# A change to a kernel

A Trainium2 kernel in Tile. Each change is traced through the code before it is run; then its result is given, and at the end why.

## The inputs

From the reference program:

~~~python
D_MODEL = 1024
BATCH = 1
SEQ = 2048
DEPTH = 1
PLE_DIM = 256
GM_HEADS = 8
GM_HEAD_DIM = 64
GM_WIDTH = GM_HEADS * GM_HEAD_DIM
GM_CHUNK = 128
ML_HEADS = 4
ML_HEAD_DIM = 128
ML_WIDTH = ML_HEADS * ML_HEAD_DIM
ML_CHUNK = 128
QK_CONV = 4
FFN_CONV = 3
D_FF = 2816
D_MIX = GM_WIDTH + ML_WIDTH
IN_COLS = 2 * GM_WIDTH + 4 * ML_WIDTH + 2 * ML_HEADS
EPS = 1e-6
kernel_name = "hymba_style_gmlp_mlstm_hybrid"
_first_inputs = setup_inputs
_narrow_inputs = setup_inputs
~~~

The reference program's inputs, by name, type and shape:

~~~text
x: float32 [1, 2048, 1024]
p: float32 [1, 1, 2048, 256]
g_mix: float32 [1, 1024]
w_in: float32 [1, 1024, 3080]
gm_ln_g: float32 [1, 512]
gm_ln_b: float32 [1, 512]
gm_ws: float32 [1, 8, 128, 128]
gm_bs: float32 [1, 8, 128]
ml_conv_w: float32 [1, 4, 1024]
ml_conv_b: float32 [1, 1024]
ml_b_i: float32 [1, 4]
ml_b_f: float32 [1, 4]
ml_norm_g: float32 [1, 512]
w_out: float32 [1, 1024, 1024]
g_ffn: float32 [1, 1024]
w_up: float32 [1, 1024, 5632]
ffn_conv_w: float32 [1, 3, 5632]
ffn_conv_b: float32 [1, 5632]
w_down: float32 [1, 2816, 1024]
g_ple: float32 [1, 1024]
w_ple_gate: float32 [1, 1024, 1024]
w_ple: float32 [1, 256, 1024]
g_final: float32 [1024]
~~~

## The kernel

This version passes the check below. Parts that the changes do not touch are left out, as marked.

~~~python
from contextlib import ExitStack
import numpy as np
import concourse.bass as bass
import concourse.tile as tile
from concourse import mybir
from concourse._compat import with_exitstack
F32 = mybir.dt.float32
F32R = mybir.dt.float32r
AF = mybir.ActivationFunctionType
ALU = mybir.AluOpType
PSUM = bass.MemoryType.PSUM
P = 128
SEQ = 2048
D = 1024
KD = D // P
TB = 512
NB = SEQ // TB
TH = 1024
NH = SEQ // TH
DFF = 2816
NJ = DFF // P
NHEAD = 4
DH = 128
# ... lines 24 to 30 stand in the diff
C_FW, C_FB = 72, 204
C_LNG, C_LNB, C_NG, C_GB = 248, 252, 256, 260
NCOL = 268
@with_exitstack
def trunk_kernel(ctx: ExitStack, tc: tile.TileContext, xT, pT, w_u, w_qk, w_v0, w_v1,
                 w_out, w_up, w_down, w_pg, w_pe, cols, bsB, wsT, out):
    nc = tc.nc
# ... lines 38 to 44 stand in the diff
    hpool = mx.enter_context(tc.tile_pool(name="hpool", bufs=2))
    xpool = mx.enter_context(tc.tile_pool(name="xpool", bufs=2))
    pacc = mx.enter_context(tc.tile_pool(name="pacc", bufs=5, space=PSUM))
    pm = mx.enter_context(tc.tile_pool(name="pm", bufs=3, space=PSUM))
# ... lines 49 to 59 stand in the diff
        lo = hpool.tile([P, KD, TB], F32R, tag="hl", name=nm + "l")
# ... lines 61 to 67 stand in the diff
    def c1(i):
        return col[:, i:i + 1]
    warm = const.tile([P, 1], F32, name="warm")
    V.memset(warm, 0.0)
    A.activation(warm, warm, AF.Copy)
    ones = const.tile([P, P], F32, name="ones")
    G.memset(ones, 1.0)
    ident = const.tile([P, P], F32, name="ident")
    G.affine_select(ident, ones, [[1, P]], ALU.is_equal, 0.0, base=0, channel_multiplier=-1)
    tri = const.tile([P, P], F32, name="tri")
    G.affine_select(tri, ones, [[1, P]], ALU.is_ge, 0.0, base=0, channel_multiplier=-1)
# ... lines 79 to 81 left out
    G.memset(mhalf, -0.5)
    one = const.tile([P, 1], F32, name="one")
    G.memset(one, 1.0)
    def wsplit(src, n, eng=None, leng=None):
        st = wpool.tile([P, 1024], F32, tag="wst", name="wst")
        DMA.dma_start(st[:, :n], src)
        hi = wpool.tile([P, 1024], F32R, tag="whi", name="whi")
        if eng is None:
            A.activation(hi[:, :n], st[:, :n], AF.Copy)
# ... lines 91 to 97 stand in the diff
        if late:
            for i, (wh, wl, mh, ml) in enumerate(pairs):
                PE.matmul(ps, wh, mh, start=(i == 0), stop=False)
                PE.matmul(ps, wh, ml, start=False, stop=False)
            for i, (wh, wl, mh, ml) in enumerate(pairs):
                PE.matmul(ps, wl, mh, start=False, stop=(i == n - 1))
            return
        for i, (wh, wl, mh, ml) in enumerate(pairs):
# ... lines 106 to 108 left out
    def wide(ps, w, h, order=range(KD), late=True):
        mm3(ps, [(w[0][:, k * 128:(k + 1) * 128], w[1][:, k * 128:(k + 1) * 128], h[0][:, k, :], h[1][:, k, :])
                 for k in order], late)
    class SumSq:
        def __init__(self, pool, tag, bufs, eng, n=TB):
            self.pool, self.tag, self.bufs, self.eng, self.n, self.a = pool, tag, bufs, eng, n, None
        def t(self, nm, dt=F32):
            return self.pool.tile([P, self.n], dt, tag=self.tag, name=nm, bufs=self.bufs)
        def add(self, x):
            s = self.t("sq")
            A.activation(s, x, AF.Square)
            if self.a is not None:
                self.eng.tensor_tensor(s, self.a, s, ALU.add)
            self.a = s
        def st1(self):
            self.sh = self.t("sh", F32R)
            V.tensor_copy(self.sh, self.a)
            self.sl = self.t("sl", F32R)
            V.tensor_tensor(self.sl, self.a, self.sh.bitcast(F32), ALU.subtract)
        def st2(self):
            self.st2a(rpool.tile([P, CPB], F32, tag="nr", name="nr")[:, :self.n // 128])
            self.st2b()
        def st2a(self, r):
            mp = pmt()[:, :self.n]
            nt = self.n // 128
            PE.matmul(mp, onesr, self.sh, start=True, stop=False)
            PE.matmul(mp, onesr, self.sl, start=False, stop=True)
            junk = self.t("junk")
            for c in range(nt):
                V.scalar_tensor_tensor(junk[:, c * 128:(c + 1) * 128], mp[:, c * 128:(c + 1) * 128], 1.0, ident, ALU.mult, ALU.mult,
                                       accum_out=r[:, c:c + 1])
            V.tensor_scalar(r, r, 1.0 / D, EPS, ALU.mult, ALU.add)
            G.tensor_tensor(r, r, mhalf[:, :nt], ALU.pow)
            self.r = r
        def st2b(self):
            r, nt = self.r, self.n // 128
            self.dg = [self.t("dg", F32R), self.t("dg", F32R)]
            rh = rpool.tile([P, CPB], F32R, tag="nrh", name="nrh")[:, :nt]
            V.tensor_copy(rh, r)
            rl = rpool.tile([P, CPB], F32R, tag="nrl", name="nrl")[:, :nt]
            V.tensor_tensor(rl, r, rh.bitcast(F32), ALU.subtract)
            idb = ident.rearrange("p (o t) -> p o t", o=1).broadcast_to([P, nt, 128])
            for v, dg in zip((rh, rl), self.dg):
                V.tensor_tensor(dg.rearrange("p (c t) -> p c t", t=128), idb,
                                v.bitcast(F32).rearrange("p (c o) -> p c o", o=1).broadcast_to([P, nt, 128]),
                                ALU.mult)
        def st3(self):
            bp = pmt()[:, :self.n]
            PE.matmul(bp, onesr, self.dg[0], start=True, stop=False)
            PE.matmul(bp, onesr, self.dg[1], start=False, stop=True)
            self.rB = rpool.tile([P, TB], F32, tag="rB", name="rB")[:, :self.n]
            A.activation(self.rB, bp, AF.Copy)
    def ysplit(x, gcol, k, h):
        A.activation(h[0][:, k, :], x, AF.Copy, scale=c1(gcol + k))
        V.scalar_tensor_tensor(h[1][:, k, :], x, c1(gcol + k), h[0][:, k, :].bitcast(F32), ALU.mult, ALU.subtract)
    def stream(src, fn):
        for k in range(0, KD, 2):
            xs = xpool.tile([P, 2, TB], F32, tag="xs", name="xs")
# ... lines 167 to 172 stand in the diff
        sm = mx.enter_context(tc.tile_pool(name="msmall", bufs=2))
        def tt(nm, dt=F32):
            return tp.tile([P, TB], dt, tag="t", name=nm, bufs=NT)
        def mssq():
            return SumSq(tp, "t", NT, V)
        h = hpair("h")
        nq = mssq()
        for k0, k1 in ((0, 1), (1, 2), (2, 4), (4, 6), (6, 8)):
            xs = xpool.tile([P, 2, TB], F32, tag="xs", name="xs")
            DMA.dma_start(xs[:, 0:k1 - k0, :], xT[0, :, k0:k1, :])
            for k in range(k0, k1):
                ysplit(xs[:, k - k0, :], C_GMIX, k, h)
                nq.add(xs[:, k - k0, :])
            if k0 == 0:
                w_first = wsplit(w_v0[0], 2 * GW[0], V, V)
        nq.st1()
        ws = big.tile([P, 8, 128], F32, name="ws")
        bias = big.tile([P, 4, 128], F32, name="bias")
        def gmlp_setup():
            DMA.dma_start(ws, wsT)
            G.affine_select(ws, ws, [[0, 8], [1, 128]], ALU.is_ge, 0.0, base=0, channel_multiplier=-1)
            bs_t = tt("bst")
            DMA.dma_start(bs_t, bsB)
# ... lines 196 to 208 left out
        late = tt("late")[:, 0:P]
# ... lines 210 to 236 left out
        for b in range(NB):
# ... lines 238 to 241 left out
            raw = b == 0
            def rc(t):
                return nq.r[:, t:t + 1] if raw else 1.0
            def tok_group(g, hooks=()):
                n = GW[g]
                hooks = dict(hooks)
# ... lines 248 to 276 left out
            rB = nq.rB
# ... lines 278 to 289 left out
            ex = sm.tile([P, 4, CPB, 4], F32, tag="ex", name="ex")
# ... lines 291 to 308 left out
            def chain3():
                mrh = tp.tile([P, CPB, 129], F32R, tag="mrh", name="mrh", bufs=1)
                mrl = tp.tile([P, CPB, 129], F32R, tag="mrl", name="mrl", bufs=1)
                V.tensor_copy(mrh, mr)
                V.tensor_tensor(mrl, mr, mrh.bitcast(F32), ALU.subtract)
# ... lines 314 to 325 left out
                for hd in range(NHEAD):
# ... lines 327 to 331 left out
                              start=False, stop=True)
                    V.tensor_copy(mend[:, 1, :, hd], mbv[:, :, 127])
                    for c in range(CPB):
                        A.activation(wD[hd][:, c, :], mbv[:, c, :], AF.Exp, scale=-1.0, bias=gc[:, c, hd:hd + 1])
                V.tensor_tensor(ex[:, 1], gc, mend[:, 1], ALU.subtract)
                V.tensor_tensor(ex[:, 2], mend[:, 0], mend[:, 1], ALU.subtract)
                V.tensor_tensor(ex[:, 3], mend[:, 0], mcs, ALU.subtract)
# ... lines 339 to 345 stand in the diff
            ps = tok_group(1, {0: [chain1], 1: [chain2], 2: [chain3]} | ({3: [pend[0].st2]} if b else {}))
            for t in range(CPB):
                evac(gv[:, t, 0:256], ps[t][:, 128:384], t)
                evac(vm1[:, t, 3, 0:128], ps[t][:, 0:128], t)
            ps = tok_group(2, ({2: [nx.st2]} if b + 1 < NB else {}) | ({1: [pend[0].st3]} if b else {}))
            mu = sm.tile([P, CPB, 2], F32, tag="mu", name="mu")
            for t in range(CPB):
# ... lines 353 to 360 left out
            V.tensor_scalar(lrs, mu[:, :, 1], EPS, None, ALU.add)
            G.tensor_tensor(lrs, lrs, mhalf, ALU.pow)
            for t in range(CPB):
                V.tensor_scalar(gv[:, t, :], gv[:, t, :], mu[:, t, 0:1], lrs[:, t:t + 1], ALU.subtract, ALU.mult)
# ... lines 365 to 382 left out
            def qk_tile(j, between=None):
                w = wsplit(w_qk[j], 1024)
                ps = acc()
                got = None
                if between is None:
                    wide(ps, w, h)
                else:
                    got = between(parts(ps, w, h))
                u = tp.tile([P, TB + 3], F32, tag="ub", name="ub")
# ... lines 392 to 507 left out
            def out_first(d):
                w = wsplit(w_out[d], 1024)
                ps = acc()
                def some(ks):
                    for k in ks:
                        c = slice(k * 128, (k + 1) * 128)
# ... lines 514 to 517 left out
            first = [out_first(d) for d in range(2)]
            f0, f1 = first[0][1], first[1][1]
# ... lines 520 to 522 left out
            for _, f in first:
                f((7,))
            if b + 1 < NB:
                hn = hpair("h")
                def split(k, x):
                    f = tt("hf")
                    V.scalar_tensor_tensor(f, x, c1(C_GMIX + k), nx.rB, ALU.mult, ALU.mult)
# ... lines 530 to 536 stand in the diff
                else:
                    w = wsplit(w_out[d], 1024)
                    ps = acc()
                    wide(ps, w, cat, (4, 5, 6, 0, 1, 2, 3, 7))
                xr = tp.tile([P, TB], F32, tag="xr", name="xr")
# ... lines 542 to 879 stand in the diff
                V.tensor_tensor(gs, gs, pp, ALU.mult)
                V.tensor_tensor(x, x, gs, ALU.add)
                f = self.fins[si]
                f.add(x)
                if len(self.segs) > 1:
                    tc.keep_in_program_order(A.activation(x, x, AF.Copy, scale=c1(C_GFIN + d)))
                if d == KD - 1:
# ... lines 887 to 893 stand in the diff
                    for si, (lo, hi) in enumerate(segs):
# ... lines 895 to 904 stand in the diff
                        last.append((d, si, ps))
                        while len(last) > lag and t > 1:
                            self.out_tile(*last.pop(0))
                        if len(segs) > 1 and (d, si) == (KD - 2, 1):
                            self.fins[0].st2()
                for o in last:
                    self.out_tile(*o)
                return self.fins
        def emit_out(o, fin):
            for k in range(KD):
                x = o.x[k]
                V.scalar_tensor_tensor(x, x, c1(C_GFIN + k), fin.rB, ALU.mult, ALU.mult)
                DMA.dma_start(out[o.i, :, k, :], x)
        def emit_half(o, fin, lo, hi, pool):
            for k in (pool + tuple(k for k in range(KD) if k not in pool)):
# ... lines 920 to 938 stand in the diff
                hooks[1] = [fin.st2]
                hooks[3] = [fin.st3, done]
            if b + 1 < NB:
                hooks.setdefault(4, []).append(n3[b + 1].st2b)
                hooks.setdefault(5, []).extend([n3[b + 1].st3, ple[b + 1].start_p, lambda b=b: ple[b + 1].start(range(4))])
                fin, = ple[b].run(hooks)
                ple[b + 1].start(range(4, KD))
                continue
            cut = (0, TB // 2, TB)
            fa, fb = ple[b].run(hooks, cut)
            fa.st3()
            fb.st2()
            emit_half(ple[b], fa, 0, TB // 2, (0, 4))
            fb.st3()
            emit_half(ple[b], fb, TB // 2, TB, (2,))
def _pack(x, p, g_mix, w_in, gm_ln_g, gm_ln_b, gm_ws, gm_bs, ml_conv_w, ml_conv_b, ml_b_i, ml_b_f, ml_norm_g,
          w_out, g_ffn, w_up, ffn_conv_w, ffn_conv_b, w_down, g_ple, w_ple_gate, w_ple, g_final):
    A_ = np.asarray
    def tiles(w):
        k, n = w.shape
        return w.reshape(k // P, P, n // P, P).transpose(2, 1, 0, 3).reshape(n // P, P, (k // P) * P)
    def pc(v):
        return A_(v).reshape(-1, P).T
    x, p, w_in = A_(x)[0], A_(p)[0, 0], A_(w_in)[0]
    xT = x.reshape(NB, TB, KD, P).transpose(0, 3, 2, 1)
    pT = p.reshape(NB, TB, 2, P).transpose(0, 3, 2, 1)
    wu, wv, wqk = w_in[:, 0:512], w_in[:, 512:1024], w_in[:, 1024:2048]
    wvm, wo, wg = w_in[:, 2048:2560], w_in[:, 2560:3072], w_in[:, 3072:3080]
# ... lines 967 to 978 left out
    d = dict(xT=xT, pT=pT, w_u=tiles(wu), w_qk=tiles(wqk), w_v0=v0, w_v1=v1, w_out=tiles(A_(w_out)[0]),
             w_up=tiles(A_(w_up)[0]), w_down=A_(w_down)[0].reshape(NJ, P, D), w_pg=tiles(A_(w_ple_gate)[0]),
             w_pe=A_(w_ple)[0].reshape(2, P, D), cols=cols, bsB=bsB, wsT=wsT)
# ... lines 982 to 995 left out
~~~

## The check

Each version is built for the chip and then run in the instruction-level simulator with its race detector on. The run must end, and the outputs must be finite and agree with the reference within bounds. A version can fail by a data race, a semaphore race, a deadlock, NaN or inf, wrong values, a read of memory that it has not written, or a refusal by the build. The simulator fills memory that was never written with NaN and refuses most reads of bytes that still belong to an earlier tile. Tile gives a tile its slot at its first write; tiles of one tag take their slots in the order in which the code first writes them, while other ready work may be reordered; a deadlock over slots is found when the kernel is built.

## Change 1, to the kernel above

~~~diff
--- before.py
+++ after.py
@@ -24,7 +24,7 @@
 CPB = TB // 128
 EPS = 1e-6
 NQ, NT = 5, 8
-SLOTS = {"k": 28, "r": 4, "w": 6, "x": 7, "l": 9, "m": 13}
+SLOTS = {"k": (28, 1024), "r": (7, 1024), "f": (4, 1024), "w": (2, 3072), "m": (8, 512), "x": (8, 512)}
 GW = [392, 384, 384, 384]
 C_GMIX, C_GFFN, C_GPLE, C_GFIN = 0, 8, 16, 24
 C_QKW, C_QKB = 32, 64
@@ -38,7 +38,7 @@
     V, A, G, PE = nc.vector, nc.scalar, nc.gpsimd, nc.tensor
     DMA = nc.sync
     const = ctx.enter_context(tc.tile_pool(name="const", bufs=1))
-    rpool = ctx.enter_context(tc.tile_pool(name="rpool", bufs=3))
+    rpool = ctx.enter_context(tc.tile_pool(name="rpool", bufs=2))
     dram = ctx.enter_context(tc.tile_pool(name="dram", bufs=1, space=bass.MemoryType.DRAM))
     mx = ExitStack()
     wpool = mx.enter_context(tc.tile_pool(name="wpool", bufs=3))
@@ -49,11 +49,11 @@
     banks = None
     def acc():
         if banks is not None:
-            return banks.tile([P, 512], F32, tag="bank", name="bank")
+            return banks.tile([P, 2, 512], F32, tag="bank", name="bank")[:, 0, :]
         return pacc.tile([P, 512], F32, tag="acc", name="acc")
     def pmt():
         if banks is not None:
-            return banks.tile([P, 512], F32, tag="bank", name="bank")
+            return banks.tile([P, 2, 512], F32, tag="bank", name="bank")[:, 0, :]
         return pm.tile([P, 512], F32, tag="pm", name="pm")
     def hpair(nm):
         hi = hpool.tile([P, KD, TB], F32R, tag="hh", name=nm + "h")
@@ -61,7 +61,7 @@
         return hi, lo
     x1s = [dram.tile([P, KD, TB], F32, name=f"x1s{b}") for b in range(NB)]
     x2s = [dram.tile([P, KD, TB], F32, name=f"x2s{b}") for b in range(NB)]
-    hds = [dram.tile([P, KD, TB], F32, name=f"hds{b}") for b in range(NB)]
+    tds = [{q: dram.tile([P, 4, TB], F32, name=f"td{s}_{q}") for q in range(1, 8)} for s in range(NH)]
     acts = [[dram.tile([P, TH], F32, name=f"act{s}_{j}") for j in range(NJ)] for s in range(NH)]
     col = const.tile([P, NCOL], F32, name="col")
     DMA.dma_start(col, cols)
@@ -91,7 +91,7 @@
         else:
             eng.tensor_copy(hi[:, :n], st[:, :n])
         lo = wpool.tile([P, 1024], F32R, tag="wlo", name="wlo")
-        (leng or G).tensor_tensor(lo[:, :n], st[:, :n], hi[:, :n].bitcast(F32), ALU.subtract)
+        (leng or V).tensor_tensor(lo[:, :n], st[:, :n], hi[:, :n].bitcast(F32), ALU.subtract)
         return hi, lo
     def mm3(ps, pairs, late=True):
         n = len(pairs)
@@ -167,6 +167,27 @@
             DMA.dma_start(xs, src[:, k:k + 2, :])
             for i in range(2):
                 fn(k + i, xs[:, i, :])
+    def ffn_in(b, kk, xs, rB, pair, one):
+        t = tds[b // 2]
+        for i in range(2):
+            V.scalar_tensor_tensor(xs[:, i, :], xs[:, i, :], c1(C_GFFN + kk + 4 * i), rB, ALU.mult, ALU.mult)
+        if b % 2 == 0:
+            for i in range(2):
+                DMA.dma_start(t[1 + i][:, kk, :], xs[:, i, :])
+            return
+        hs = pair()
+        for i in range(2):
+            DMA.dma_start(hs[:, i, :], t[1 + i][:, kk, :])
+        DMA.dma_start(t[3][:, kk, :], xs[:, 1, :])
+        t5, t7, t6, t4 = one(), one(), one(), one()
+        V.tensor_tensor(t7, xs[:, 1, :], xs[:, 0, :], ALU.subtract)
+        DMA.dma_start(t[7][:, kk, :], t7)
+        V.tensor_tensor(t5, xs[:, 0, :], hs[:, 0, :], ALU.subtract)
+        DMA.dma_start(t[5][:, kk, :], t5)
+        V.tensor_tensor(t6, t7, hs[:, 0, :], ALU.add)
+        DMA.dma_start(t[6][:, kk, :], t6)
+        V.tensor_tensor(t4, hs[:, 1, :], t6, ALU.subtract)
+        DMA.dma_start(t[4][:, kk, :], t4)
     with mx:
         big = mx.enter_context(tc.tile_pool(name="mbig", bufs=1))
         tp = mx.enter_context(tc.tile_pool(name="mtmp", bufs=2))
@@ -339,7 +360,7 @@
                 V.scalar_tensor_tensor(ex[:, 0], bc, -1.0, mcs, ALU.mult, ALU.subtract)
                 A.activation(ex, ex, AF.Exp)
                 V.tensor_scalar(ex[:, 1], ex[:, 1], DH ** -0.5, None, ALU.mult)
-            nx = SumSq(tp, "t", NT, G)
+            nx = SumSq(tp, "t", NT, V)
             if b + 1 < NB:
                 stream(xT[b + 1], lambda k, x: nx.add(x))
                 nx.st1()
@@ -530,7 +551,7 @@
                     A.activation(hn[0][:, k, :], f, AF.Copy)
                     V.tensor_tensor(hn[1][:, k, :], f, hn[0][:, k, :].bitcast(F32), ALU.subtract)
                 stream(xT[b + 1], split)
-            nf = SumSq(tp, "t", NT, G)
+            nf = SumSq(tp, "t", NT, V)
             for d in range(KD):
                 if d < 2:
                     ps = first[d][0]
@@ -542,338 +563,245 @@
                 DMA.dma_start(xr, xT[b, :, d, :])
                 V.tensor_tensor(xr, xr, ps, ALU.add)
                 DMA.dma_start(x1s[b][:, d, :], xr)
-                nf.add(xr)
-            nf.st1()
+                if b + 1 < NB:
+                    nf.add(xr)
+            if b + 1 < NB:
+                nf.st1()
             def make_h(b=b, nf=nf):
-                def one_h(k, x):
-                    f = tt("hx")
-                    V.scalar_tensor_tensor(f, x, c1(C_GFFN + k), nf.rB, ALU.mult, ALU.mult)
-                    DMA.dma_start(hds[b][:, k, :], f)
-                stream(x1s[b], one_h)
+                for kk in range(4):
+                    xs = xpool.tile([P, 2, TB], F32, tag="xs", name="xs")
+                    DMA.dma_start(xs, x1s[b][:, kk::4, :])
+                    ffn_in(b, kk, xs, nf.rB, lambda: xpool.tile([P, 2, TB], F32, tag="xs", name="hs"), lambda: tt("hx"))
             pend = (nf, make_h)
             if b + 1 < NB:
                 h, nq = hn, nx
-        nf.st2()
-        nf.st3()
-        make_h()
     with ExitStack() as fx:
         big = fx.enter_context(tc.tile_pool(name="fbig", bufs=1))
         fhalo = big.tile([P, 2 * NJ, 2], F32, name="fhalo")
-        G.memset(fhalo, 0.0)
+        r3 = big.tile([P, NB, CPB], F32, name="r3")
         U = fx.enter_context(tc.tile_pool(name="slots", bufs=1, reuse_waits="tile"))
-        banks = fx.enter_context(tc.tile_pool(name="banks", bufs=8, space=PSUM, reuse_waits="tile"))
+        banks = fx.enter_context(tc.tile_pool(name="banks", bufs=4, space=PSUM, reuse_waits="tile"))
         HALF = 512
-        def S4(tag, nm, dt=F32):
-            return U.tile([P, 1024], dt, tag=tag, name=nm, bufs=SLOTS[tag])
-        def S2(tag, nm, dt=F32):
-            return U.tile([P, 516], dt, tag=tag, name=nm, bufs=SLOTS[tag])
+        ORDER = (1, 2, 6, 5, 7, 3, 4)
+        def slot(tag, nm, dt=F32):
+            n, size = SLOTS[tag]
+            return U.tile([P, size], dt, tag=tag, name=nm, bufs=n)
+        def bank2(nm):
+            return banks.tile([P, 2, 512], F32, tag="bank", name=nm)
         class Slots:
             def __init__(self, tag):
                 self.tag = tag
             def tile(self, shape, dt, tag, name, bufs):
-                return S2(self.tag, name, dt)[:, :shape[1]]
-        ORDER = (1, 2, 6, 5, 7, 3, 4)
-        def load2(src, tag, nm):
-            t = S2(tag, nm)[:, :HALF]
+                return slot(self.tag, name, dt)[:, :shape[1]]
+        def pairs(t):
+            return t.rearrange("p (i t) -> p i t", t=HALF)
+        def load2(src, nm):
+            t = slot("x", nm)
             DMA.dma_start(t, src)
             return t
-        def halves(x, tag, nm, eng):
-            t = S4(tag, nm, F32R)
+        def halves(x, tag, nm):
+            t = slot(tag, nm, F32R)
             A.activation(t[:, :HALF], x, AF.Copy)
-            eng.tensor_tensor(t[:, HALF:], x, t[:, :HALF].bitcast(F32), ALU.subtract)
+            V.tensor_tensor(t[:, HALF:], x, t[:, :HALF].bitcast(F32), ALU.subtract)
             return t
-        def tcombo(prod, get, eng, sub):
-            if prod == 1:
-                x = get(0, 0)
-            elif prod == 2:
-                x = get(1, 0)
-            elif prod == 3:
-                x = get(1, 1)
-            elif prod == 5:
-                x = get(0, 1)
-                eng.tensor_tensor(x, x, get(0, 0), ALU.subtract)
-            elif prod == 7:
-                x = get(1, 1)
-                eng.tensor_tensor(x, x, get(0, 1), ALU.subtract)
-            else:
-                x = get(1, 1)
-                eng.tensor_tensor(x, x, get(0, 1), ALU.subtract)
-                eng.tensor_tensor(x, x, get(0, 0), ALU.add)
-                if prod == 4:
-                    sub.tensor_tensor(x, get(1, 0), x, ALU.subtract)
-            return x
+        def split(x, tag, nm):
+            hi, lo = slot(tag, nm, F32R), slot(tag, nm, F32R)
+            A.activation(hi, x, AF.Copy)
+            V.tensor_tensor(lo, x, hi.bitcast(F32), ALU.subtract)
+            return hi, lo
         class Steps:
             def __init__(self):
-                self.steps = []
-            def add(self, mm, post=None, **early):
-                self.steps.append((mm, post, early))
-            def run(self, ahead):
-                n = len(self.steps)
-                at = {k: 0 for k in ahead}
-                for i, (mm, post, _) in enumerate(self.steps):
-                    for k, far in ahead.items():
-                        while at[k] < min(n, i + far + 1):
-                            f = self.steps[at[k]][2].get(k)
-                            if f:
-                                f()
-                            at[k] += 1
+                self.steps, self.early = [], []
+            def add(self, mm, post=None, early=()):
+                i = len(self.steps)
+                self.steps.append((mm, post))
+                for far, fn in early:
+                    self.early.append((i - far, i, len(self.early), fn))
+            def run(self):
+                early = sorted(self.early, key=lambda e: e[:3])
+                at = 0
+                for i, (mm, post) in enumerate(self.steps):
+                    while at < len(early) and early[at][0] <= i:
+                        early[at][3]()
+                        at += 1
                     mm()
                     if post:
                         post()
         steps = Steps()
-        def up_half(s):
-            blk = (2 * s, 2 * s + 1)
-            T = {}
-            def build_t(prod):
+        T = {}
+        def build_t(s, prod, kk):
+            T[prod, kk] = halves(load2(tds[s][prod][:, kk, :], "hx"), "k", "tt")
+        class Up:
+            def __init__(self, s, j):
+                self.s, self.j, self.op = s, j, {}
+            def load(self):
+                j = self.j
+                self.w = pairs(slot("w", "wr"))
+                DMA.dma_start(self.w[:, 0:2, :], w_up[j].rearrange("p (i t) -> p i t", t=HALF))
+                DMA.dma_start(self.w[:, 2, :], w_up[NJ + j][:, :HALF])
+                DMA.dma_start(self.w[:, 5, :], w_up[NJ + j][:, HALF:])
+            def prep(self, prod):
+                w = self.w
+                if prod == 4:
+                    t = halves(w[:, 5, :], "r", "sw")
+                    self.op[4] = (t[:, :HALF], t[:, HALF:])
+                    return
+                if prod == 1:
+                    x, two = w[:, 0:2, :], (1, 2)
+                elif prod == 6:
+                    V.tensor_tensor(w[:, 4, :], w[:, 2, :], w[:, 5, :], ALU.add)
+                    V.tensor_tensor(w[:, 3, :], w[:, 4, :], w[:, 0, :], ALU.subtract)
+                    x, two = w[:, 3:5, :], (6, 5)
+                else:
+                    x, two = w[:, 0:2, :], (7, 3)
+                    V.tensor_tensor(x, x, w[:, 2:4, :], ALU.subtract)
+                hi, lo = split(x.rearrange("p i t -> p (i t)"), "r", "sw")
+                for i, p in enumerate(two):
+                    self.op[p] = (hi[:, i * HALF:(i + 1) * HALF], lo[:, i * HALF:(i + 1) * HALF])
+            def mm(self, prod):
+                if prod == 1:
+                    self.B = bank2("ub")
+                elif prod == 2:
+                    self.A = bank2("ua")
+                ps = {1: self.B, 6: self.B, 7: self.B, 4: self.B}.get(prod)
+                ps = ps[:, 0, :] if ps is not None else self.A[:, 0 if prod == 2 else 1, :]
+                hi, lo = self.op.pop(prod)
                 for kk in range(4):
-                    x = tcombo(prod, lambda kh, th: load2(hds[blk[th]][:, 4 * kh + kk, :], "x", "hx"), V, V)
-                    T[prod, kk] = halves(x, "k", "tt", V)
-            class J:
-                def __init__(self, j):
-                    self.j, self.s2, self.s, self.fc = j, None, {}, {}
-                def load(self):
-                    self.w = []
-                    for a in range(2):
-                        t = S4("w", "wr")
-                        DMA.dma_start(t, w_up[a * NJ + self.j])
-                        self.w.append(t)
-                def scombo(self, prod):
-                    a11, a12 = self.w[0][:, :HALF], self.w[0][:, HALF:]
-                    a21, a22 = self.w[1][:, :HALF], self.w[1][:, HALF:]
-                    if prod in (1, 2, 4):
-                        x = {1: a11, 2: a12, 4: a22}[prod]
-                    else:
-                        x = S2("m", "sx")[:, :HALF]
-                        if prod == 6:
-                            self.s1 = S2("m", "sx")[:, :HALF]
-                            G.tensor_tensor(self.s1, a21, a22, ALU.add)
-                            G.tensor_tensor(x, self.s1, a11, ALU.subtract)
-                            self.s2 = x
-                        elif prod == 5:
-                            x = self.s1
-                        elif prod == 7:
-                            G.tensor_tensor(x, a11, a21, ALU.subtract)
-                        else:
-                            G.tensor_tensor(x, a12, self.s2, ALU.subtract)
-                    self.s[prod] = halves(x, "r", "sw", G)
-                def mm(self, prod):
+                    t, c = T[prod, kk], slice(kk * 128, (kk + 1) * 128)
+                    first = kk == 0 and prod in (1, 2, 5)
+                    last, on = kk == 3, prod in (6, 7, 3, 4)
+                    PE.matmul(ps, hi[:, c], t[:, :HALF], start=first, stop=False, skip_group_check=on)
+                    PE.matmul(ps, hi[:, c], t[:, HALF:], start=False, stop=False, skip_group_check=on)
+                    PE.matmul(ps, lo[:, c], t[:, :HALF], start=False, stop=last, skip_group_check=on)
+            def snap(self, ps):
+                t = slot("m", "sn")
+                A.activation(t, ps, AF.Copy)
+                return t
+            def conv(self, a, ps):
+                jj = a * NJ + self.j
+                ps = ps.rearrange("p i t -> p (i t)")
+                f = slot("f", "fc")
+                A.activation(f, ps, AF.Identity, scale=c1(C_FW + jj * 3 + 2), bias=c1(C_FB + jj))
+                for i in (1, 2):
+                    w = c1(C_FW + jj * 3 + 2 - i)
+                    V.scalar_tensor_tensor(f[:, i:TH], ps[:, 0:TH - i], w, f[:, i:TH], ALU.mult, ALU.add)
+                    if self.s:
+                        V.scalar_tensor_tensor(f[:, 0:i], fhalo[:, jj, 2 - i:2], w, f[:, 0:i], ALU.mult, ALU.add)
+                if not self.s:
+                    A.activation(fhalo[:, jj, :], ps[:, TH - 2:TH], AF.Copy)
+                if a == 0:
+                    A.activation(f, f, AF.Silu)
+                return f
+            def post(self, prod):
+                ua, ub = self.A if prod != 1 else None, self.B
+                if prod == 1:
+                    self.p1 = self.snap(ub[:, 0, :])
+                elif prod == 2:
+                    V.tensor_tensor(ua[:, 0, :], ua[:, 0, :], self.p1, ALU.add)
+                elif prod == 6:
+                    self.q = self.snap(ub[:, 0, :])
+                elif prod == 5:
+                    self.p5 = self.snap(ua[:, 1, :])
+                elif prod == 7:
+                    V.tensor_tensor(ub[:, 1, :], ub[:, 0, :], self.p5, ALU.add)
+                elif prod == 3:
+                    V.tensor_tensor(ua[:, 1, :], ua[:, 1, :], self.q, ALU.add)
+                    self.fa = self.conv(0, ua)
+                else:
+                    f = self.conv(1, ub)
+                    V.tensor_tensor(f, f, self.fa, ALU.mult)
+                    DMA.dma_start(acts[self.s][self.j], f)
+        def up_half(s, extra):
+            for j in range(NJ):
+                o = Up(s, j)
+                for prod in ORDER:
+                    early = list(extra.get((j, prod), ()))
                     if prod == 1:
-                        self.A = acc()
-                    elif prod in (2, 5):
-                        self.B = acc()
-                    ps = self.A if prod in (1, 6, 7, 4) else self.B
-                    w = self.s.pop(prod)
-                    for kk in range(4):
-                        t, c = T[prod, kk], slice(kk * 128, (kk + 1) * 128)
-                        first = kk == 0 and prod in (1, 2, 5)
-                        last, on = kk == 3, prod in (6, 7, 3, 4)
-                        PE.matmul(ps, w[:, c], t[:, :HALF], start=first, stop=False, skip_group_check=on)
-                        PE.matmul(ps, w[:, c], t[:, HALF:], start=False, stop=False, skip_group_check=on)
-                        PE.matmul(ps, w[:, HALF + kk * 128:HALF + (kk + 1) * 128], t[:, :HALF], start=False, stop=last, skip_group_check=on)
-                def snap(self, ps):
-                    t = S2("m", "sn")[:, :HALF]
-                    A.activation(t, ps, AF.Copy)
-                    return t
-                def conv(self, a, t, ps, plus):
-                    jj = a * NJ + self.j
-                    u = S2("l", "fu")
-                    if plus is None:
-                        A.activation(u[:, 2:HALF + 2], ps, AF.Copy)
-                    else:
-                        V.tensor_tensor(u[:, 2:HALF + 2], ps, plus, ALU.add)
-                    return jj, u
-                def taps(self, a, t, jj, u):
-                    A.activation(u[:, 0:2], fhalo[:, jj, :], AF.Copy)
-                    A.activation(fhalo[:, jj, :], u[:, HALF:HALF + 2], AF.Copy)
-                    f = S2("l", "fc")[:, :HALF]
-                    A.activation(f, u[:, 2:HALF + 2], AF.Identity, scale=c1(C_FW + jj * 3 + 2), bias=c1(C_FB + jj))
-                    for i in (1, 0):
-                        V.scalar_tensor_tensor(f, u[:, i:HALF + i], c1(C_FW + jj * 3 + i), f, ALU.mult, ALU.add)
-                    if a == 0:
-                        A.activation(f, f, AF.Silu)
-                    self.fc[a, t] = f
-                def give(self, t):
-                    x = self.fc[0, t]
-                    V.tensor_tensor(x, x, self.fc[1, t], ALU.mult)
-                    DMA.dma_start(acts[s][self.j][:, t * HALF:(t + 1) * HALF], x)
-                def post(self, prod):
-                    if prod == 1:
-                        self.p1 = self.snap(self.A)
-                    elif prod == 2:
-                        self.taps(0, 0, *self.conv(0, 0, self.B, self.p1))
-                    elif prod == 6:
-                        self.q = self.snap(self.A)
-                    elif prod == 5:
-                        self.p5 = self.snap(self.B)
-                    elif prod == 7:
-                        self.late = self.conv(1, 1, self.A, self.p5)
-                    elif prod == 3:
-                        self.taps(0, 1, *self.conv(0, 1, self.B, self.q))
-                    else:
-                        self.taps(1, 0, *self.conv(1, 0, self.A, None))
-                        self.taps(1, 1, *self.late)
-                        self.give(0)
-                        self.give(1)
-            for p in range(NJ // 2):
-                pair = [J(2 * p + i) for i in range(2)]
-                for prod in ORDER:
-                    for i, o in enumerate(pair):
-                        early = {"sprep": lambda o=o, prod=prod: o.scombo(prod)}
-                        if prod == 1:
-                            early["load"] = o.load
-                        if p == 0 and i == 0:
-                            early["tprep"] = lambda prod=prod: build_t(prod)
-                        steps.add(lambda o=o, prod=prod: o.mm(prod), lambda o=o, prod=prod: o.post(prod), **early)
-        wd = {}
-        n3 = {}
-        r3 = big.tile([P, NB, CPB], F32, name="r3")
-        def down_half(s):
-            blk = (2 * s, 2 * s + 1)
-            got = {}
-            NK = NJ // 2
-            class D:
-                def __init__(self):
-                    self.t, self.sw = {}, {}
-                def load(self, prod, k):
-                    if s == 0 and prod in (1, 2):
-                        j = 2 * k + prod - 1
-                        wd[j] = S4("k", "wd")
-                        DMA.dma_start(wd[j], w_down[j])
-                    need = {1: ((0, 0),), 2: ((1, 0),), 3: ((1, 1),), 5: ((0, 1), (0, 0)), 7: ((1, 1), (0, 1)),
-                            6: ((1, 1), (0, 1), (0, 0)), 4: ((1, 1), (0, 1), (0, 0), (1, 0))}[prod]
-                    for kh, th in need:
-                        got[prod, k, kh, th] = load2(acts[s][2 * k + kh][:, th * HALF:(th + 1) * HALF], "x", "ax")
-                def prep(self, prod, k):
-                    x = tcombo(prod, lambda kh, th: got.pop((prod, k, kh, th)), V, G)
-                    self.t[prod, k] = halves(x, "w", "tt", V)
-                    if prod != 2:
-                        a11, a21 = wd[2 * k][:, :HALF], wd[2 * k][:, HALF:]
-                    if prod != 1:
-                        a12, a22 = wd[2 * k + 1][:, :HALF], wd[2 * k + 1][:, HALF:]
-                    if prod == 1:
-                        x = a11
-                    elif prod in (2, 4):
-                        x = a12 if prod == 2 else a22
-                    else:
-                        x = S2("m", "sx")[:, :HALF]
-                        if prod == 7:
-                            G.tensor_tensor(x, a11, a21, ALU.subtract)
-                        elif prod == 5:
-                            G.tensor_tensor(x, a21, a22, ALU.add)
-                        elif prod == 6:
-                            V.tensor_tensor(x, a21, a22, ALU.add)
-                            G.tensor_tensor(x, x, a11, ALU.subtract)
-                        else:
-                            V.tensor_tensor(x, a12, a21, ALU.subtract)
-                            V.tensor_tensor(x, x, a22, ALU.subtract)
-                            G.tensor_tensor(x, x, a11, ALU.add)
-                    self.sw[prod, k] = halves(x, "r", "sw", G)
-                def mm(self, prod, k):
-                    if k == 0:
-                        if prod == 1:
-                            self.A = [acc() for _ in range(4)]
-                        elif prod in (2, 5):
-                            self.B = [acc() for _ in range(4)]
-                    bank = self.A if prod in (1, 6, 7, 4) else self.B
-                    t, w = self.t.pop((prod, k)), self.sw.pop((prod, k))
-                    for d in range(4):
-                        c = slice(d * 128, (d + 1) * 128)
-                        first = k == 0 and prod in (1, 2, 5)
-                        last, on = k == NK - 1, prod in (6, 7, 3, 4)
-                        PE.matmul(bank[d], w[:, c], t[:, :HALF], start=first, stop=False, skip_group_check=on)
-                        PE.matmul(bank[d], w[:, c], t[:, HALF:], start=False, stop=False, skip_group_check=on)
-                        PE.matmul(bank[d], w[:, HALF + d * 128:HALF + (d + 1) * 128], t[:, :HALF], start=False, stop=last, skip_group_check=on)
-                def snap(self, bank):
-                    out = []
-                    for d in range(4):
-                        t = S2("m", "sn")[:, :HALF]
-                        A.activation(t, bank[d], AF.Copy)
-                        out.append(t)
-                    return out
-                def fetch(self, fh, th):
-                    self.x = [load2(x1s[blk[th]][:, 4 * fh + d, :], "l", "xr") for d in range(4)]
-                def give(self, fh, th, bank, plus):
-                    b = blk[th]
-                    if b not in n3:
-                        n3[b] = SumSq(Slots("l"), None, None, G)
-                    for d in range(4):
-                        x = self.x[d]
-                        V.tensor_tensor(x, x, bank[d], ALU.add)
-                        if plus is not None:
-                            V.tensor_tensor(x, x, plus[d], ALU.add)
-                        DMA.dma_start(x2s[b][:, 4 * fh + d, :], x)
-                        n3[b].add(x)
-                def post(self, prod):
-                    if prod == 1:
-                        self.p1 = self.snap(self.A)
-                    elif prod == 2:
-                        self.give(0, 0, self.B, self.p1)
-                    elif prod == 6:
-                        self.q = self.snap(self.A)
-                    elif prod == 5:
-                        self.p5 = self.snap(self.B)
-                    elif prod == 7:
-                        self.give(1, 1, self.A, self.p5)
-                    elif prod == 3:
-                        self.give(0, 1, self.B, self.q)
-                    else:
-                        self.give(1, 0, self.A, None)
-            def norms():
-                for b in norm_of:
-                    n3[b].st1()
-                    n3[b].st2a(r3[:, b, :])
-            norm_of = (0, 1) if s else ()
-            o = D()
-            for prod in ORDER:
-                for k in range(NK):
-                    post = None
-                    early = {"load": lambda prod=prod, k=k: o.load(prod, k),
-                             "sprep": lambda prod=prod, k=k: o.prep(prod, k)}
-                    if k == NK - 1:
-                        post = lambda prod=prod: o.post(prod)
-                    elif s and prod == 1 and k == 5:
-                        post = norms
-                    if k == NK - 1:
-                        if prod in (2, 7, 3, 4):
-                            early["xload"] = lambda prod=prod: o.fetch(*{2: (0, 0), 7: (1, 1), 3: (0, 1), 4: (1, 0)}[prod])
-                    steps.add(lambda prod=prod, k=k: o.mm(prod, k), post, **early)
-        for s in range(NH):
-            up_half(s)
-        for s in range(NH):
-            down_half(s)
-        steps.run({"load": 6, "xload": 2, "tprep": 8, "sprep": 3})
-        def split4(src, raw, tag, gl=G):
-            st = S4(raw, "wst")
+                        early.append((9, o.load))
+                    if prod in (1, 6, 7, 4):
+                        early.append((4, lambda o=o, prod=prod: o.prep(prod)))
+                    steps.add(lambda o=o, prod=prod: o.mm(prod), lambda o=o, prod=prod: o.post(prod), early)
+        n3 = [SumSq(Slots("m"), None, None, V) for b in range(NB)]
+        class Down:
+            def __init__(self, s, th):
+                self.s, self.th, self.b, self.w, self.op = s, th, 2 * s + th, {}, {}
+            def load(self, j):
+                w = self.w[j] = slot("w", "wd")
+                DMA.dma_start(w[:, 0:1024], w_down[j])
+                DMA.dma_start(w[:, 1024:1536], acts[self.s][j][:, self.th * HALF:(self.th + 1) * HALF])
+            def prep(self, j):
+                w = self.w.pop(j)
+                t = halves(w[:, 1024:1536], "r", "at")
+                self.op[j] = split(w[:, 0:1024], "r", "wd") + (t,)
+            def fetch(self):
+                self.x = []
+                for q in range(4):
+                    x = pairs(slot("f", "xr"))
+                    DMA.dma_start(x, x1s[self.b][:, 2 * q:2 * q + 2, :])
+                    self.x.append(x)
+            def mm(self, j):
+                if j == 0:
+                    self.ps = [bank2("dn") for _ in range(4)]
+                hi, lo, t = self.op.pop(j)
+                for d in range(KD):
+                    ps, c = self.ps[d // 2][:, d % 2, :], slice(d * 128, (d + 1) * 128)
+                    PE.matmul(ps, hi[:, c], t[:, :HALF], start=(j == 0), stop=False)
+                    PE.matmul(ps, hi[:, c], t[:, HALF:], start=False, stop=False)
+                    PE.matmul(ps, lo[:, c], t[:, :HALF], start=False, stop=(j == NJ - 1))
+            def post(self):
+                n = n3[self.b]
+                for q in range(4):
+                    x = self.x[q]
+                    V.tensor_tensor(x, x, self.ps[q], ALU.add)
+                    DMA.dma_start(x2s[self.b][:, 2 * q:2 * q + 2, :], x)
+                    for i in range(2):
+                        n.add(x[:, i, :])
+                n.st1()
+        def down_half(s, extra):
+            for th in range(2):
+                o = Down(s, th)
+                for j in range(NJ):
+                    early = [(3, lambda o=o, j=j: o.load(j)), (2, lambda o=o, j=j: o.prep(j))]
+                    if j == NJ - 1:
+                        early.append((2, o.fetch))
+                    early.extend(extra.get((th, j), ()))
+                    steps.add(lambda o=o, j=j: o.mm(j), o.post if j == NJ - 1 else None, early)
+        wpg, wpe = {}, []
+        def split4(src, tag):
+            st = slot("r", "wst")
             DMA.dma_start(st, src)
-            hi, lo = S4(tag, "whi", F32R), S4(tag, "wlo", F32R)
-            A.activation(hi, st, AF.Copy)
-            gl.tensor_tensor(lo, st, hi.bitcast(F32), ALU.subtract)
-            return hi, lo
-        wpg, wpe = {}, []
-        def pg(d):
-            if d not in wpg:
-                wpg[d] = split4(w_pg[d], "w", "k")
-            return wpg[d]
+            return split(st, tag, "wg")
         class Ple:
             def __init__(self, i):
                 self.i, self.x, self.h = i, [], []
             def start(self, ds=range(KD)):
                 i = self.i
                 for d in ds:
-                    x = load2(x2s[i][:, d, :], "x" if i % 2 == 0 and d < 7 else "l", "xg")
-                    h = S4("k", "hg", F32R)
+                    if i % 2 == 0:
+                        x = load2(x2s[i][:, d, :], "xg")
+                    else:
+                        if d % 2 == 0:
+                            self.xp = pairs(slot("f", "xg"))
+                            DMA.dma_start(self.xp, x2s[i][:, d:d + 2, :])
+                        x = self.xp[:, d % 2, :]
+                    h = slot("k", "hg", F32R)
                     A.activation(h[:, :TB], x, AF.Copy, scale=c1(C_GPLE + d))
                     V.scalar_tensor_tensor(h[:, TB:], x, c1(C_GPLE + d), h[:, :TB].bitcast(F32), ALU.mult, ALU.subtract)
                     self.x.append(x)
                     self.h.append(h)
             def start_p(self):
-                self.p = split4(pT[self.i].rearrange("p k t -> p (k t)"), "w", "w")
+                t = slot("w", "pp", F32R)
+                raw = slot("r", "praw")
+                DMA.dma_start(raw, pT[self.i].rearrange("p k t -> p (k t)"))
+                A.activation(t[:, 0:1024], raw, AF.Copy)
+                V.tensor_tensor(t[:, 1024:2048], raw, t[:, 0:1024].bitcast(F32), ALU.subtract)
+                self.p = t[:, 0:1024], t[:, 1024:2048]
             def out_tile(self, d, si, ps):
                 lo, hi = self.segs[si]
                 pp = acc()[:, :hi - lo]
                 mm3(pp, [(wpe[k][0][:, d * 128:(d + 1) * 128], wpe[k][1][:, d * 128:(d + 1) * 128],
                           self.p[0][:, k * TB + lo:k * TB + hi], self.p[1][:, k * TB + lo:k * TB + hi]) for k in range(2)])
-                gs = S2("m", "gs")[:, :hi - lo]
+                gs = slot("m", "gs")[:, :hi - lo]
                 x = self.x[d][:, lo:hi]
                 V.tensor_tensor(gs, ps, n3[self.i].rB[:, lo:hi], ALU.mult)
                 A.activation(gs, gs, AF.Sigmoid)
@@ -887,7 +815,7 @@
                     f.st1()
             def run(self, hooks, cut=(0, TB)):
                 self.segs = segs = list(zip(cut, cut[1:]))
-                self.fins = [SumSq(Slots("m"), None, None, V if len(segs) > 1 else G, hi - lo) for lo, hi in segs]
+                self.fins = [SumSq(Slots("m"), None, None, V, hi - lo) for lo, hi in segs]
                 last = []
                 lag = 2 - len(segs)
                 for t in range(KD + len(segs) - 1):
@@ -895,10 +823,10 @@
                         d = t - si
                         if not 0 <= d < KD:
                             continue
-                        w = pg(d)
+                        w = wpg[d]
                         ps = acc()[:, :hi - lo]
                         mm3(ps, [(w[0][:, k * 128:(k + 1) * 128], w[1][:, k * 128:(k + 1) * 128],
-                                  self.h[k][:, lo:hi], self.h[k][:, TB + lo:TB + hi]) for k in range(KD)], d > 0)
+                                  self.h[k][:, lo:hi], self.h[k][:, TB + lo:TB + hi]) for k in range(KD)])
                         if si == 0:
                             for fn in hooks.get(d, ()):
                                 fn()
@@ -920,19 +848,54 @@
                 x = o.x[k][:, lo:hi]
                 (G if k in pool else V).tensor_tensor(x, x, fin.rB, ALU.mult)
                 DMA.dma_start(out[o.i, :, k, lo:hi], x)
-        pg(0)
         ple = [Ple(b) for b in range(NB)]
-        ple[0].start()
+        nl = SumSq(Slots("m"), None, None, V)
+        def last_sum(k):
+            nl.add(load2(x1s[NB - 1][:, k, :], "xl"))
+        def last_in(kk):
+            xs = pairs(slot("f", "xl"))
+            DMA.dma_start(xs, x1s[NB - 1][:, kk::4, :])
+            ffn_in(NB - 1, kk, xs, nl.rB, lambda: pairs(slot("f", "hl")), lambda: slot("x", "tl"))
+        ex = {}
+        def at(j, prod, *fns):
+            ex.setdefault((j, prod), []).extend((0, f) for f in fns)
+        for kk in range(4):
+            for prod in ORDER:
+                ex.setdefault((0, prod), []).append((8, lambda prod=prod, kk=kk: build_t(0, prod, kk)))
+        for k in range(KD):
+            at(3 + k // 2, (2, 7)[k % 2], lambda k=k: last_sum(k))
+        at(7, 2, nl.st1)
+        at(7, 5, nl.st2)
+        at(7, 3, nl.st3)
+        for kk in range(4):
+            at(8 + 2 * kk, 5, lambda kk=kk: last_in(kk))
+        up_half(0, ex)
+        ex = {}
+        for i, (prod, kk) in enumerate((p, k) for p in ORDER for k in range(4)):
+            ex.setdefault((i // 18, 4 + i % 18), []).append((0, lambda prod=prod, kk=kk: build_t(1, prod, kk)))
+        down_half(0, ex)
+        ex = {}
+        for b in range(2):
+            at(1 + b, 5, lambda b=b: n3[b].st2a(r3[:, b, :]))
+        up_half(1, ex)
+        ex = {}
+        def pg(d):
+            wpg[d] = split4(w_pg[d], "k")
+        for d in range(KD):
+            ex.setdefault((0, 4 + 2 * d), []).append((0, lambda d=d: pg(d)))
+            ex.setdefault((1, 3 + 2 * d), []).append((0, lambda d=d: ple[0].start((d,))))
+        ex.setdefault((1, 19), []).append((0, ple[0].start_p))
+        down_half(1, ex)
+        steps.run()
         n3[0].st2b()
         n3[0].st3()
-        wpe.extend(split4(w_pe[k], "w", "r") for k in range(2))
-        ple[0].start_p()
+        wpe.extend(split4(w_pe[k], "r") for k in range(2))
         fin = None
         for b in range(NB):
             hooks = {}
             if b == 0:
                 for c in (2, 3):
-                    hooks[c - 1] = [n3[c].st1, lambda c=c: n3[c].st2a(r3[:, c, :])]
+                    hooks[c - 1] = [lambda c=c: n3[c].st2a(r3[:, c, :])]
             if fin is not None:
                 def done(fin=fin, o=ple[b - 1]):
                     emit_out(o, fin)
~~~

### Trace

1. The diff, hunk by hunk.
 - `SLOTS` becomes (count, size): k 28x1024, r 7x1024, f 4x1024, w 2x3072, m 8x512, x 8x512.
 - `rpool` goes from 3 bufs to 2.
 - `acc`/`pmt` in the second phase return half of a two-bank tile.
 - `hds` gives way to `tds`, seven products per half.
 - `wsplit` and several `SumSq` move from G to V.
 - `ffn_in` is new; `make_h` calls it with stepped slices `kk::4`.
 - Block 3's norm moves to `last_sum`/`last_in`.
 - The up stage is rewritten (`Up`), and the down stage becomes a plain product (`Down`).
 - `fhalo` loses its memset, and `banks` is 4 x 2 banks.
 - `Ple` takes its tiles from new tags, and the hooks are rescheduled.

2. Space. Old slots, padded to 32 B: 38 x 4096 + 29 x 2080 = 155,648 + 60,320 = 215,968 B. New: 114,688 + 28,672 + 16,384 + 24,576 + 16,384 + 16,384 = 217,088 B, so +1,120. `rpool` drops one 2,048 B `rB` plus small tiles. The net is about 930 B or more below a version that fits. The SBUF page's 208 KiB is already exceeded by the passing pools, so the builder's limit is higher; the new total does not exceed the old. PSUM: 4 x 4 KiB = 16 KiB, exactly eight banks. Closed.

3. Does `rpool` with 2 bufs starve the mixer? At b=0 `nq.rB` and `nx.rB` are live. At b=1 `h` is `hn`, already normalised, and `rc` returns 1.0. `nf.rB` can then take the slot of `nq.rB`, and the next `nx.rB` the older one after `split`. Other uses of `rB` are left out. In the tail, at b=1, `n3[1].rB` is live to d=7; `fin.rB` is consumed by `done` at hook 3, and `n3[2].st3` at hook 5 takes that slot. Two suffice.

4. `ffn_in` values. The old combos were 5=(0,1)-(0,0), 7=(1,1)-(0,1), 6=7+(0,0), 4=(1,0)-6. New: `t5`=xs0-hs0, `t7`=xs1-xs0, `t6`=t7+hs0, `t4`=hs1-t6. `kk::4` over 8 gives kk and kk+4, matching `c1(C_GFFN + kk + 4 * i)`. Products 1 and 2 come from the even block, 3 from the odd. All agree. The even block's DMAs to `t[1]`, `t[2]` precede the odd block's reads, and Tile tracks those DRAM tiles.

5. Slots in `make_h`. `xs` and `hs` fill both `xs` buffers, and the next `xs` waits only on finished reads. In tag `t`, first writes are t7, t5, t6, t4. Two must coexist (t7 with t6, t6 with t4), where the old code needed one. NT is 8. The place of the `make_h` call is left out, so the occupancy there cannot be counted; nothing printed shows seven held.

6. `Up` weights. w0=a11, w1=a12, w2=a21, w5=a22. Prep 6: w4=a21+a22, w3=w4-a11, giving operands (6,5)=(w3,w4). Prep 7: w[0:2]-w[2:4] = (a11-a21, a12-s2), giving (7,3). Prep 4: a22. All match the old `scombo`, and w3 is written before it is read.

7. `Up` slots. Tag w: load(j) at step 7j-9; w(j-2) is last used at 7j-12. Two suffice. Tag r: at step 3 the live ones are (6,5) 2, (7,3) 2, (4) 1, next (1,2) 2 = 7. At step 5: (7,3) 2, (4) 1, next (1,2) 2, next (6,5) 2 = 7. Fits. Tag k: 7 x 4 = 28.

8. PSUM in `Up`. ub0 takes 1, 6, 7, 4; ua0 takes 2; ua1 takes 5 and 3. By the PSUM page in the Trainium skill a first matmul clears its whole 2 KiB bank; starts at 1, 2 and 5 lie in three different banks, so no running sum is lost. V writes ua0, ub1 and ua1 as fp32, each with one PSUM input and one SBUF input, which is legal. No matmul accumulates on those V-written values within the tile. Outputs: ua=(p1+2, 5+3+q), ub=(final, 7+p5), as before.

9. `conv`. Shift i uses tap 2-i: i=1 is tap 1, i=2 is tap 0, matching the old offsets. At s=1, i=1 adds halo[1] to f[0], and i=2 adds halo[0:2] to f[0:2]. `fhalo[:, jj]` is written for every jj at s=0 before any read at s=1, and s=0 skips the read; the missing memset is harmless. Reads cover both banks, written by then.

10. `Down`. `w_down[j]` is [P,1024]; output d uses columns d*128, bank `ps[d // 2][:, d % 2]`, starting at j=0 and stopping at j=21. `x1s[:, 2q:2q+2]` matches `ps[q]`. Tag r: prep(k+2) comes before mm(k), asking for 9 of 7. A cycle? mm(k) needs only op(k) and takes no r slot, so PE frees three while the prep waits. No cycle. Tag w: at each step prep(k+2) sorts before load(k+3), so one slot serves while Up's j=0 load holds the other.

11. Long holds. n3[0] and n3[1] keep sh, sl (4 of 8 m) from `Down` to up steps (1,5), (2,5). Snaps need at most 2 more and junk one: 7. Slots come from a free pool, so holding is not blocking. `nl` at j=7: sh, sl, q, junk, dg, dg, p5 = 7. Tag f with `last_in`: 2 plus conv's 2 = 4.

12. T for s=1 is built at (0,4..21) and (1,4..13), after the last up matmul of s=0 is emitted. In down 1, `pg` takes 16 k and `ple[0]` 8; `ple[1].start(range(4))` makes 28. The other four start after run 0. Tag x: 8 for `ple[0]`, released by `done` in b=1 before `ple[2]`. Tag f: four pairs for `ple[1]`, released in b=2 before `ple[3]`. Tag w: two p tiles, with ple[0]'s freed before ple[2]'s.

13. Banks in `Ple`. b=0, t=2: ps0, ps1, ps2 plus `mp` = 4, then `mp` frees for pp. b=3, two segments, lag 0: live are ps(0,0), (1,0), (0,1), and at t=2 (2,0) = 4, then `pp = acc()` needs a fifth. Deadlock? ps(0,0)'s last reader is `V.tensor_tensor(gs, ps, n3[self.i].rB...)`, which does not read pp. V may run it first, being other ready work, and the release then feeds pp. `keep_in_program_order` sits on the later ACT scale, not on this read. Closed, with the slimmest margin in the change.

14. Names. `split` and `ex` are rebound after their mixer uses. `at` reads the current `ex`, while each `up_half` has already consumed its own. `Slots.tile` matches `SumSq.t`'s keywords. `self.xp` survives from an even d to the next odd d.

15. Weighing. No arithmetic, ordering or initialisation fault follows from the printed lines. The remaining risk is a slot deadlock: first the fifth bank in the last block, closed by the independent V read of `ps`; second the `t` occupancy around `make_h`, whose call is unseen. The forecast is that the version passes.

Verdict before the run: it passes the check (chance of passing: 77 in 100).

### Result

The version passed the check. It also gave the right result on a Trainium2 chip.

## Why change 1 passed

A near version deadlocked:

~~~text
DeadlockException: Deadlock detected!
Tile xr_17586 (needed by I-17587, InstDMACopy from kernel.py::740) is waiting for a slot of tag 'f' of pool 'slots' (bufs=4); all of that tag's slots are held by xg_16999, xg_17143, xg_17287, xg_17431.
Tile hg_18108 (needed by I-18109, InstActivation from kernel.py::788) is waiting for a slot of tag 'k' of pool 'slots' (bufs=28); all of that tag's slots are held by hg_17001, hg_17072, hg_17145, hg_17216, hg_17289, hg_17360, hg_17433, hg_17504, hg_17974, hg_17979, hg_17984, hg_17989, wg_16192, wg_16193, wg_16266, wg_16267, wg_16340, wg_16341, wg_16414, wg_16415, wg_16488, wg_16489, wg_16562, wg_16563, wg_16636, wg_16637, wg_16710, wg_16711.
[cut]
~~~

From that version to this one:

~~~diff
--- before.py
+++ after.py
@@ -778,5 +778,5 @@
                 i = self.i
                 for d in ds:
-                    if i % 2:
+                    if i % 2 == 0:
                         x = load2(x2s[i][:, d, :], "xg")
                     else:
@@ -792,5 +792,5 @@
             def start_p(self):
                 t = slot("w", "pp", F32R)
-                raw = t[:, 2048:3072].bitcast(F32)
+                raw = slot("r", "praw")
                 DMA.dma_start(raw, pT[self.i].rearrange("p k t -> p (k t)"))
                 A.activation(t[:, 0:1024], raw, AF.Copy)
~~~

The deciding place is tag `f` (4 slots) at the end of `down_half(1, ex)`. `ple[0].start((d,))` is scheduled at `(1, 3 + 2 * d)`, so all eight tiles are started by j=17. `Down.fetch`, queued two steps before j=21, then wants four `f` slots for `xr`. `if i % 2 == 0:` sends `ple[0]` to `load2`, tag `x` (8 slots), which leaves `f` for `fetch`.

The near version had `if i % 2:`. The other line that differs, `raw` in `start_p`, moves a temporary from the `w` tile to a slot of tag `r`, and touches neither `f` nor `k`. Four paired `xg` tiles of `ple[0]` filled `f`, and the message says that `xr_17586` waits while `xg_16999`, `xg_17143`, `xg_17287` and `xg_17431` hold it. By the code the cycle likely closes through the banks. `Down.mm` takes four `bank2` tiles, all of `banks`, and `post` cannot use them up without `xr`. `ple[0]` releases its `x` only after matmuls that need a bank.

The wait of `hg_18108` on `k` is likely a consequence. Its holders are 16 `wg` and 12 `hg`, the full 28 that this version also reaches. The rule comes from the code and the message: when all of a tag's slots are held, at least one slot's release must not depend on work behind the tile that waits.

The trace in hindsight. The forecast was right. Step 12 came nearest to the deciding point: it puts 8 tiles of `ple[0]` in `x` and the pairs of `ple[1]` in `f`. It never sets `fetch` against `ple[0]`, so the risk that the near run exposes was not closed by argument. Step 5 rested on a left-out call of `make_h`, and step 3 on left-out uses of `rB`. The pass settles both for the build, and also the fifth bank of step 13 in the two-segment block. Step 13 called the bank count the slimmest margin; the near run failed on the slots of `f`.

To carry over. When a change prefetches a later stage's long-lived tiles during an earlier stage, list every request the earlier stage still makes of that tag, and check that the holders' release does not need banks or results that the waiting stage holds.
